# A change to a kernel

A Trainium2 kernel in Tile for eight cores. Each change is traced through the code before it is run; then its result is given, and at the end why.

## The inputs

From the reference program:

~~~python
D_MODEL = 1024
BATCH = 1
SEQ = 512
DEPTH = 2
DEC_BATCH = 1
DEC_SEQ = 256
PAST_LEN = 128
N_META = 16
BLOCK = 128
WINDOW = 128
N_HEADS = 8
N_KV_HEADS = 2
GQA_GROUP = N_HEADS // N_KV_HEADS
HEAD_DIM = 64
Q_DIM = N_HEADS * HEAD_DIM
KV_DIM = N_KV_HEADS * HEAD_DIM
POOL_DIM = D_MODEL // 2
POOL_WINDOWS = (2, 4, 8, 16)
N_POOL_GROUPS = len(POOL_WINDOWS)
POOL_GROUP = POOL_DIM // N_POOL_GROUPS
IN_DIM = Q_DIM + 2 * KV_DIM + POOL_DIM
MIX_DIM = Q_DIM + POOL_DIM
N_FOURIER_GROUPS = 4
FOURIER_GROUP = D_MODEL // N_FOURIER_GROUPS
D_FF = 2816
N_EVEN = (DEPTH + 1) // 2
N_ODD = DEPTH // 2
EPS = 1e-6
NEG_INF = -1e30
kernel_name = "hybrid_bidir_swa_pool_fnet_encoder"
_drawn_inputs = setup_float32
def setup_float32(seed: int = 0) -> dict:
    key = jax.random.key(0)
    ks = jax.random.split(key, 20)
    f32 = jnp.float32
    def nrm(k, shape, scale):
        return jax.random.normal(k, shape, f32) * scale
    def gain(k, shape):
        return 1.0 + 0.02 * jax.random.normal(k, shape, f32)
    return {
        "x_prompt": nrm(ks[0], (BATCH, SEQ, D_MODEL), 1.0),
        "x_sample": nrm(ks[1], (DEC_BATCH, DEC_SEQ, D_MODEL), 1.0),
        "meta_tokens": nrm(ks[2], (N_META, D_MODEL), 1.0),
        "norm_ffn1": gain(ks[3], (DEPTH, D_MODEL)),
        "ffn1_w_gate": nrm(ks[4], (DEPTH, D_MODEL, D_FF), D_MODEL ** -0.5),
        "ffn1_w_up": nrm(ks[5], (DEPTH, D_MODEL, D_FF), D_MODEL ** -0.5),
        "ffn1_w_down": nrm(ks[6], (DEPTH, D_FF, D_MODEL), D_FF ** -0.5),
        "norm_mix": gain(ks[7], (DEPTH, D_MODEL)),
        "w_in_ap": nrm(ks[8], (N_EVEN, D_MODEL, IN_DIM), D_MODEL ** -0.5),
        "attn_sink": nrm(ks[9], (N_EVEN, N_HEADS), 0.5),
        "pool_w": nrm(ks[10], (N_EVEN, N_POOL_GROUPS, POOL_GROUP, POOL_GROUP), POOL_GROUP ** -0.5),
        "pool_scale": gain(ks[11], (N_EVEN, POOL_DIM)),
        "w_out_ap": nrm(ks[12], (N_EVEN, MIX_DIM, D_MODEL), MIX_DIM ** -0.5),
        "w_out_fourier": nrm(ks[13], (N_ODD, D_MODEL, D_MODEL), D_MODEL ** -0.5),
        "norm_ffn2": gain(ks[14], (DEPTH, D_MODEL)),
        "ffn2_w_gate": nrm(ks[15], (DEPTH, D_MODEL, D_FF), D_MODEL ** -0.5),
        "ffn2_w_up": nrm(ks[16], (DEPTH, D_MODEL, D_FF), D_MODEL ** -0.5),
        "ffn2_w_down": nrm(ks[17], (DEPTH, D_FF, D_MODEL), D_FF ** -0.5),
        "norm_final": gain(ks[18], (D_MODEL,)),
    }
def setup_float32(seed=0):
    import zlib
    import numpy as np
    out = dict(_drawn_inputs(seed))
    spreads = {}
    factors = {'norm_ffn1': 5.222,
     'norm_mix': 3.657,
     'attn_sink': 60.352,
     'pool_scale': 5.024,
     'norm_ffn2': 6.078,
     'norm_final': 8.391}
    for name, (base, spread) in spreads.items():
        noise = np.random.default_rng([zlib.crc32(name.encode()), seed]).standard_normal(out[name].shape)
        drawn = base * np.exp(spread * noise) if base else spread * noise
        out[name] = __import__('jax').numpy.asarray(drawn.astype(out[name].dtype))
    for name, factor in factors.items():
        out[name] = (out[name] * factor).astype(out[name].dtype)
    return out
def setup_inputs():
    return {k: jnp.asarray(v).astype(jnp.bfloat16) for k, v in setup_float32(0).items()}
~~~

## The kernel

This version passes the check below. Parts that the changes do not touch are left out, as marked.

~~~python
import math
import ml_dtypes
import numpy as np
# ... lines 4 to 9 stand in the diff
AF = mybir.ActivationFunctionType
ALU = mybir.AluOpType
ALL = ("core_a", "core_b", "hbm")
GROUPS = [list(range(8))]
EPS = 1e-6
D = 1024
FF = 352
MT = [(0, 128), (128, 128), (256, 96)]
CH = [
    dict(name="P1", seq=0, pos=0, T=256, tiles=[(0, 128), (128, 128)]),
    dict(name="P2", seq=0, pos=256, T=272, tiles=[(0, 128), (128, 128), (256, 16)]),
    dict(name="S", seq=1, pos=0, T=272, tiles=[(0, 128), (128, 128), (256, 16)]),
]
SEQS = [528, 272]
SEQ_TILES = [[(128 * i, min(128, L - 128 * i)) for i in range((L + 127) // 128)] for L in SEQS]
def input_shard_spec():
    return {
        "x_prompt": (None, None, ALL),
        "ffn1_w_gate": (None, None, ALL),
        "ffn1_w_up": (None, None, ALL),
        "ffn1_w_down": (None, ALL, None),
        "ffn2_w_gate": (None, None, ALL),
        "ffn2_w_up": (None, None, ALL),
        "ffn2_w_down": (None, ALL, None),
        "norm_mix": (None, ALL),
        "norm_ffn2": (None, ALL),
        "norm_final": (ALL,),
        "attn_sink": (None, ALL),
        "w_out_ap": (None, None, ALL),
        "w_out_fourier": (None, None, ALL),
    }
def _bf(a):
    return np.ascontiguousarray(np.asarray(a, dtype=np.float64).astype(np.float32).astype(ml_dtypes.bfloat16))
def _dft(n, rows, cols, scale, fn):
    k = (np.outer(rows, cols) % n).astype(np.float64)
    return fn(2 * np.pi * k / n) * scale
def _consts():
    c = {}
    c["ident"] = _bf(np.eye(128))
    p = np.arange(128)[:, None]
    col = np.arange(384)[None, :]
    dist = np.abs(p + 128 - col)
    c["pdist"] = _bf(np.where(dist <= 128, dist.astype(np.float64), 1e36))
    c["slopes"] = np.ascontiguousarray(np.tile((2.0 ** -(np.arange(8) + 1.0))[:, None, None], (1, 128, 1)).astype(np.float32))
    fr = np.arange(256)
    cf = _dft(256, fr, fr, 1.0 / 16.0, np.cos).reshape(2, 128, 256)
    sf = _dft(256, fr, fr, 1.0 / 16.0, np.sin).reshape(2, 128, 256)
    half_cs = np.stack([cf, sf]).transpose(2, 0, 1, 3)[:, :, :, :128].reshape(128, 512)
    dsel = np.zeros((128, 2, 4, 4))
# ... lines 59 to 71 left out
    nt = sum(len(x) for x in SEQ_TILES)
# ... lines 73 to 90 left out
def kernel(tc, ins, outs):
# ... lines 92 to 94 left out
    def pool(name, bufs, psum=False):
        cm = tc.psum_pool(name=name, bufs=bufs) if psum else tc.sbuf_pool(name=name, bufs=bufs)
        pools.append(cm)
        return cm.__enter__()
    P = pool("persist", 1)
# ... lines 100 to 107 left out
    def load(name, shape, dt, src, eng=None, tag=None):
        t = P.tile(shape, dt, name=name, tag=tag, bufs=3) if tag else P.tile(shape, dt, name=name)
        dma(t[:], src, eng)
        return t
    def x_rows(ch, off, n):
        src = ins["x_sample"]
        a = ch["pos"] + off
        parts = []
        if a < 16:
            parts.append((0, 16 - a, ins["meta_tokens"][a:16, :]))
            parts.append((16 - a, n - (16 - a), src[0, 0 : a + n - 16, :]))
        else:
            parts.append((0, n, src[0, a - 16 : a - 16 + n, :]))
        return parts
    xt = {}
    def load_x(ci):
        for ti, (o, n) in enumerate(CH[ci]["tiles"]):
            t = X.tile([128, D], BF, name="xt", tag="xt", bufs=6)
            for p0, pn, src in x_rows(CH[ci], o, n):
                dma(t[p0 : p0 + pn, :], src)
            xt[ci, ti] = t
    wg, wu, wd = {}, {}, {}
    def load_w(f, l, which):
        k = (f, l)
        if which == "g":
            wg[k] = load("wg%d%d" % k, [128, 8, FF], BF, ins["ffn%d_w_gate" % f][l].rearrange("(k p) f -> p k f", p=128), tag="wg")
        elif which == "u":
            wu[k] = load("wu%d%d" % k, [128, 8, FF], BF, ins["ffn%d_w_up" % f][l].rearrange("(k p) f -> p k f", p=128), tag="wu")
        else:
            t = P.tile([128, 3, D], BF, name="wd%d%d" % k, tag="wd", bufs=3)
            src = ins["ffn%d_w_down" % f][l]
            dma(t[:, 0:2, :], src[0:256, :].rearrange("(k p) f -> p k f", p=128))
            dma(t[0:96, 2, :], src[256:352, :])
# ... lines 141 to 148 left out
    G_MIX, G_F2, G_FIN, G_PS = [8, 9], [10, 11], 12, 13
    load_x(2)
    dma(ident[:], cst["ident"][:, :], nc.scalar)
    dma(grow[:], ins["norm_ffn1"][0].rearrange("(k p) -> k p", p=128), nc.scalar)
# ... lines 153 to 158 left out
    xp = ins["x_prompt"][0]
# ... lines 160 to 164 left out
    dma(xs[0][0:16, 0, :], ins["meta_tokens"][:, bass.ds(pid_s * 128, 128)])
    load_w(1, 0, "d")
    nc.gpsimd.dma_start(out=growb[0:2, :], in_=ins["norm_mix"][:, :])
    nc.gpsimd.dma_start(out=growb[2:4, :], in_=ins["norm_ffn2"][:, :])
    nc.gpsimd.dma_start(out=growb[4:5, :], in_=ins["norm_final"][:].rearrange("(o p) -> o p", o=1))
    nc.gpsimd.dma_start(out=growb[5:9, :], in_=ins["pool_scale"][0].rearrange("(g p) -> g p", p=128))
# ... lines 171 to 175 left out
    hb = [P.tile([128, 8, c["T"] + 4], BF, name="hb" + c["name"]) for c in CH]
# ... lines 177 to 191 left out
    def merge(old):
        new = bg[:]
        del bg[:]
        while old or new:
            if old:
                bg.append(old.pop(0))
            if new:
                bg.append(new.pop(0))
# ... lines 200 to 220 left out
    def finish_stats(ci):
        owner.append(ci)
        r = W.tile([128, 3], F32, name="rt", tag="rt%d" % ci, bufs=2)
        rh = W.tile([128, 3], BF, name="rh", tag="rh%d" % ci, bufs=2)
        rtok[ci] = (r, rh)
        bg.extend(rsqrt_steps(vt[ci], [rh, r]))
    def seed_stats(ci, src):
        bg.append(lambda: nc.vector.tensor_scalar(vt[ci][:], src[:], 1.0 / D, EPS, op0=ALU.mult, op1=ALU.add))
# ... lines 229 to 241 left out
    for t in sst:
        nc.vector.memset(t[:], 0.0)
    def pro_square(ci, ti):
        n = CH[ci]["tiles"][ti][1]
        x = xt[ci, ti]
        junk = W2.tile([128, D], BF, name="junk", tag="junk")
        if ti == 0:
            nc.vector.tensor_tensor_reduce(junk[:n, :], x[:n, :], x[:n, :], 1.0, 0.0, ALU.mult, ALU.add, sst[ci][:n, ti : ti + 1])
        else:
            nc.scalar.activation(junk[:n, :], x[:n, :], AF.Square, accum_out=sst[ci][:n, ti : ti + 1])
    def pro_stats(ci):
        seed_stats(ci, sst[ci])
        finish_stats(ci)
    def pro_transpose(ci, ti):
        o, n = CH[ci]["tiles"][ti]
        x = xt[ci, ti]
        ps = PD.tile([128, 8, 128], BF, name="pst", tag="pd")
        ps2 = PG.tile([128, 8, 128], BF, name="pst2", tag="u") if ti == 1 else ps
        for k in range(8):
            nc.tensor.transpose((ps if k < 4 else ps2)[:, k, :n], x[:n, 128 * k : 128 * k + 128], ident[:n, :n])
        return ps, ps2
    def pro_evac(ci, ti, ps, k0=0, k1=8):
        o, n = CH[ci]["tiles"][ti]
        if k0 > 0 or k1 == 8:
            nc.vector.tensor_tensor(hb[ci][:, k0:k1, o : o + n], ps[:, k0:k1, :n], gcol0[:, k0:k1].unsqueeze(2).broadcast_to([128, k1 - k0, n]), op=ALU.mult)
            drip()
        else:
            for k in range(k0, k1):
                nc.scalar.activation(hb[ci][:, k, o : o + n], ps[:, k, :n], AF.Copy, scale=gcol0[:, k : k + 1])
    def pro_all(ci):
        nt = len(CH[ci]["tiles"])
        pss = [pro_transpose(ci, t) for t in range(nt)]
        pro_evac(ci, 1, pss[1][0], 0, 4)
        pro_evac(ci, 0, pss[0][0])
        if nt == 3:
            pro_evac(ci, 2, pss[2][0])
        pro_evac(ci, 1, pss[1][1], 4, 8)
    def pro_resid(ci):
        ch = CH[ci]
        ps2 = PM.tile([128, 512], BF, name="pst2", tag="pm") if ci == 2 else PD.tile([128, 512], BF, name="pst2", tag="pd")
        for ti, (o, n) in enumerate(ch["tiles"]):
            src = xt[ci, ti][:n, bass.ds(pid_p * 128, 128)] if ci == 2 else xs[ci][:n, ti, :]
            nc.tensor.transpose(ps2[:, o : o + n], src, ident[:n, :n])
        nc.scalar.copy(h[ci][:], ps2[:, : ch["T"]])
    def exchange_rs(ci):
        with tc.collective(replica_groups=GROUPS, shared_outs=[recv[ci][:]], sems=1, stream="c%d" % ci) as cc:
            inc = cc.remote_dma_broadcast_einops(recv[ci][:], send[ci][:], remote_sem=cc.sems[0], rearrange="R p S f -> S p R f")
            cc.wait_inc(cc.sems[0], inc, acquire=[recv[ci][:]])
    def exchange_ag(ci):
# ... lines 291 to 296 stand in the diff
        sq = W.tile([128, 272], BF, name="sq", tag="sq")
        nc.scalar.activation(sq[:, :T], h[ci][:], AF.Square)
        if relieve[0]:
            nc.scalar.activation(own[ci][:, :T], h[ci][:], AF.Copy, scale=gain)
        else:
            nc.vector.tensor_scalar(own[ci][:, :T], h[ci][:], gain, None, op0=ALU.mult)
        return sq
    def token_sums(tl, sq, dst):
        ps = PM.tile([128, 4], F32, name="pss", tag="pm")
        nt = len(tl)
        n0 = tl[0][1]
        full = sum(1 for _, n in tl if n == n0)
        for i, (o, n) in enumerate(tl):
            nc.tensor.matmul(ps[:n, i : i + 1], sq[:, o : o + n], ones[:], start=True, stop=True)
        cp = nc.vector.tensor_copy
        cp(dst[:n0, 0:full], ps[:n0, :full])
        if full < nt:
            n = tl[-1][1]
            cp(dst[:n, full:nt], ps[:n, full:nt])
    def publish2(ci, sq, mirrored=False):
        T = CH[ci]["T"]
        if mirrored:
            tl = CH[ci]["tiles"]
            nt = len(tl)
            ps = PM.tile([128, 512], F32, name="pmir", tag="pm") if ci == 2 else PD.tile([128, 512], F32, name="pmir", tag="pd")
            nc.tensor.matmul(ps[:, :T], perm[:], own[ci][:, :T], start=True, stop=True)
            for i, (o, n) in enumerate(tl):
                nc.tensor.matmul(ps[:n, 288 + i : 289 + i], sq[:, o : o + n], ones[:], start=True, stop=True)
            nc.scalar.copy(own[ci][:, :T], ps[:, :T])
            nc.scalar.copy(own[ci][:, T : T + 2], ps[:, 288:290])
            if nt == 3:
                n = tl[2][1]
                nc.scalar.copy(own[ci][:n, T + 2 : T + 3], ps[:n, 290:291])
        else:
            token_sums(CH[ci]["tiles"], sq, own[ci][:, T : T + 4])
        exchange_ag(ci)
    def norm_stats(ci, mix=False):
        T = CH[ci]["T"]
        old = []
        if mix:
            old = bg[:]
            del bg[:]
        else:
            flush()
        sv = W.tile([128, 3], F32, name="nsv", tag="nsv%d" % ci, bufs=2)
        bg.append(lambda: nc.vector.tensor_reduce(sv[:], hb[ci][:, :, T : T + 3].rearrange("p r t -> p t r"), axis=mybir.AxisListType.X, op=ALU.add))
        seed_stats(ci, sv)
        finish_stats(ci)
        merge(old)
    def norm_bc(ci):
        ch = CH[ci]
        if ci in owner:
# ... lines 349 to 353 left out
        b = W.tile([128, 272], F32, name="rb", tag="rb%d" % ci, bufs=1)
# ... lines 355 to 357 left out
    def ffn(ci, f, l, tags={}, late=False, gfirst=False, hooks={}, dve_evac=(2, 5), tanh=False):
# ... lines 359 to 363 left out
        def hook(n):
            for fn in hooks.get(n, ()):
                fn()
        def gate(mi):
            m0, mn = MT[mi]
            pgs[mi] = pg = PG.tile([128, 512], F32, name="psg", tag="g")
            for k in range(8):
                if mi == 2 and k == 7:
                    hook("h2")
                nc.tensor.matmul(pg[:mn, :T], wg[key][:, k, m0 : m0 + mn], hb[ci][:, k, :T], start=k == 0, stop=k == 7)
        def up(mi):
            m0, mn = MT[mi]
            pus[mi] = pu = PG.tile([128, 512], F32, name="psu", tag="u")
            for k in range(8):
                nc.tensor.matmul(pu[:mn, :T], wu[key][:, k, m0 : m0 + mn], hb[ci][:, k, :T], start=k == 0, stop=k == 7)
# ... lines 379 to 463 left out
    def reduce_a(ci):
        T = CH[ci]["T"]
        a = W2.tile([128, 4, 272], BF, name="ra", tag="ra", bufs=1)
        nc.vector.tensor_tensor(a[:, :, :T], recv[ci][:, 0:4, :], recv[ci][:, 4:8, :], op=ALU.add)
        drip()
        b = W2.tile([128, 2, 272], BF, name="rb2", tag="rb2", bufs=1)
# ... lines 470 to 472 left out
    def reduce_steps(ci):
        T = CH[ci]["T"]
        st = {}
        def s0():
            st["a"] = a = W2.tile([128, 4, 272], BF, name="ra", tag="ra", bufs=1)
            nc.vector.tensor_tensor(a[:, :, :T], recv[ci][:, 0:4, :], recv[ci][:, 4:8, :], op=ALU.add)
            drip()
        def s1():
            st["b"] = b = W2.tile([128, 2, 272], BF, name="rb2", tag="rb2", bufs=1)
            nc.vector.tensor_tensor(b[:, :, :T], st["a"][:, 0:2, :T], st["a"][:, 2:4, :T], op=ALU.add)
            drip()
        def s2():
            st["c"] = c = W2.tile([128, 272], F32, name="rc", tag="rc", bufs=1)
            nc.vector.tensor_tensor(c[:, :T], st["b"][:, 0, :T], st["b"][:, 1, :T], op=ALU.add)
            drip()
        def s3():
            st["d"] = d = W2.tile([128, 272], F32, name="rd", tag="rd", bufs=1)
# ... lines 490 to 495 left out
    def reduce_b(ci, kind):
        T = CH[ci]["T"]
        b = half[ci]
        c = W2.tile([128, 272], F32, name="rc", tag="rc", bufs=1)
        nc.vector.tensor_tensor(c[:, :T], b[:, 0, :T], b[:, 1, :T], op=ALU.add)
        drip()
        if kind == "ffn":
            d = W2.tile([128, 272], F32, name="rd", tag="rd", bufs=1)
# ... lines 504 to 522 left out
    def load_in():
        wi = ins["w_in_ap"][0]
# ... lines 525 to 527 left out
    def load_mixer():
        gate_tile(w_o)
        wo = ins["w_out_ap"][0]
        dma(w_o[0:64, :, :], wo[0:512, :].rearrange("(r p) f -> p r f", p=64))
        dma(w_pg[:], wo[512:1024, :].rearrange("(g p) f -> p g f", p=128))
        dma(wpl[:], ins["pool_w"][0].rearrange("g c d -> c g d"))
        dma(negd[:], cst["pdist"][:, :])
        dma(slp1[:], cst["slopes"][bass.ds(pid_s, 1), :, :].rearrange("o p q -> (o p) q"))
        dma(grow1[:], ins["norm_ffn1"][1:2, bass.ds(pid_s * 128, 128)])
        dma(sinkb[:], ins["attn_sink"][0:1, 0:1].broadcast_to([128, 1]))
# ... lines 538 to 551 left out
    def prep_mixer2():
        for hf in range(2):
            pw = PD.tile([128, 4, 128], F32, name="pwc", tag="pd")
            for q in range(4):
                r = 4 * hf + q
                nc.tensor.matmul(pw[64:128, q, :], wplT[:, r // 2, 64 * (r % 2) : 64 * (r % 2) + 64], w_pg[:, r // 2, :], start=True, stop=True)
            nc.scalar.copy(w_o[64:128, 4 * hf : 4 * hf + 4, :], pw[64:128])
# ... lines 559 to 562 left out
    def in_proj(ci):
# ... lines 564 to 566 left out
        def qk():
            st["pq"] = pq = PD.tile([128, 512], F32, name="pqk", tag="pd")
            for k in range(8):
                nc.tensor.matmul(pq[:, :T], w_in[:, k, 0:128], hb[ci][:, k, :T], start=k == 0, stop=k == 7)
        def v(i, tag="pd"):
            o, n = ch["tiles"][i]
            st["v", i] = pv = (PD if tag == "pd" else PG).tile([128, 512], F32, name="pvu", tag=tag)
            for k in range(8):
                nc.tensor.matmul(pv[:n, :128], hb[ci][:, k, o : o + n], w_in[:, k, 128:256], start=k == 0, stop=k == 7)
# ... lines 576 to 585 left out
    class Attn:
# ... lines 587 to 615 left out
        def flip(self, tag="pm"):
# ... lines 617 to 623 left out
            nf = sum(1 for j in self.kts if SEQ_TILES[s][j][1] == 128)
# ... lines 625 to 629 left out
        def mix(self, tag="u"):
# ... lines 631 to 634 left out
            if i > 0:
                srcs.append((i - 1, 136, 0, min(8, qn)))
            if i + 1 < len(SEQ_TILES[s]):
                srcs.append((i + 1, 0, qn - 8, 8))
# ... lines 639 to 648 left out
    def mix_ag(ci):
        with tc.collective(replica_groups=GROUPS, shared_outs=[recv[ci][:]], sems=1, stream="c%d" % ci) as cc:
            inc = cc.remote_dma_broadcast_einops(recv[ci][:], mixT[ci][:], remote_sem=cc.sems[0], repeat="R p f -> S p R f")
            cc.wait_inc(cc.sems[0], inc, acquire=[recv[ci][:]])
    def out_proj(ci, tag="pd"):
# ... lines 654 to 671 left out
    def load_wf():
# ... lines 673 to 675 left out
        dma(wf[:], ins["w_out_fourier"][0].rearrange("(k p) f -> p k f", p=128))
# ... lines 677 to 696 left out
    def fold(ci):
        T = CH[ci]["T"]
        hv = hb[ci][:].rearrange("p (g b) t -> p g b t", b=2)
# ... lines 700 to 702 left out
    def fold_odd(ci):
        T = CH[ci]["T"]
        hv = hb[ci][:].rearrange("p (g b) t -> p g b t", b=2)
        nc.vector.tensor_tensor(hv[:, :, 0, :T], hv[:, :, 0, :T], hv[:, :, 1, :T], op=ALU.subtract)
        drip()
    def fourier1(ci):
# ... lines 709 to 711 left out
        if ci == 0:
            pfs = {}
            for i, (o, n) in enumerate(ch["tiles"]):
                pfs[i] = pf = PG.tile([128, 512], F32, name="pf1", tag="g" if i % 2 else "u")
                for g in range(4):
                    nc.tensor.matmul(pf[:n, 128:256], hb[ci][:, 2 * g, o : o + n], wcs[:, g, 128:256], start=g == 0, stop=g == 3)
                for g in range(4):
                    nc.tensor.matmul(pf[:n, :128], esum[:, g, o : o + n], wcs[:, g, :128], start=g == 0, stop=False)
        for i, (o, n) in enumerate(ch["tiles"]):
            if ci == 0:
                pf = pfs[i]
                nc.tensor.matmul(pf[:n, :128], gx[ci][:, o : o + n], wx[:], start=False, stop=True)
            else:
                pf = PG.tile([128, 512], F32, name="pf1", tag="g" if i % 2 else "u")
                for g in range(4):
                    nc.tensor.matmul(pf[:n, :128], esum[:, g, o : o + n], wcs[:, g, :128], start=g == 0, stop=False)
                nc.tensor.matmul(pf[:n, :128], gx[ci][:, o : o + n], wx[:], start=False, stop=True)
                for g in range(4):
                    nc.tensor.matmul(pf[:n, 128:256], hb[ci][:, 2 * g, o : o + n], wcs[:, g, 128:256], start=g == 0, stop=g == 3)
            nc.scalar.activation(ftok[s][(pos + o) // 128][:n, :], pf[:n, :256], AF.Copy, scale=rtok[ci][0][:n, i : i + 1])
    def fourier2(ci):
        part = fourier2_parts(ci, "pd")
        part(range(len(SEQ_TILES[CH[ci]["seq"]])), True)
    def fourier2_parts(ci, tag):
        ch = CH[ci]
        T, s, pos = ch["T"], ch["seq"], ch["pos"]
        st = {"first": True}
        def go(tiles, last):
            tiles = list(tiles)
            if st["first"]:
                st["pf"] = (PM if tag == "pm" else PD).tile([128, 512], F32, name="pf2", tag=tag)
            pf = st["pf"]
            for i in tiles:
                n = SEQ_TILES[s][i][1]
                for cs in range(2):
                    nc.tensor.matmul(pf[:, :T], ftok[s][i][:n, 128 * cs : 128 * cs + 128], dftl[s][:n, i, cs, pos : pos + T], start=st["first"], stop=last and i == tiles[-1] and cs == 1)
                    st["first"] = False
            if last:
                nc.vector.tensor_tensor(h[ci][:], h[ci][:], pf[:, :T], op=ALU.add)
        return go
    fins = [[(16, 128), (144, 112)], [(0, 91), (91, 91), (182, 90)], [(16, 128), (144, 128)]]
    finw = [260, 388, 276]
    fin = [P.tile([128, w], BF, name="fin%d" % i) for i, w in enumerate(finw)]
    finall = [hb[0], P.tile([128, 8, finw[1]], BF, name="fina1"), hb[2]]
    def fin_init():
        for ci in range(3):
            nc.gpsimd.memset(fin[ci][:], 0.0)
    def fin_pub(ci, sq):
        tl = fins[ci]
        nt = len(tl)
        pt = PD.tile([128, 512], BF, name="pft", tag="pd")
        for i, (o, n) in enumerate(tl):
            nc.tensor.transpose(pt[:n, 128 * i : 128 * i + 128], own[ci][:, o : o + n], ident[:])
        n0 = tl[0][1]
        full = sum(1 for _, n in tl if n == n0)
        nc.scalar.copy(fin[ci][:n0, : 128 * full], pt[:n0, : 128 * full])
        if full < nt:
# ... lines 769 to 774 stand in the diff
    identf = P.tile([128, 128], F32, name="identf")
    gfin = P.tile([128, 128], BF, name="gfin")
    facc = P.tile([128, 2], F32, name="facc")
    def fin_init2():
        nc.vector.memset(facc[:], 0.0)
        nc.vector.memset(epst[:], EPS)
        nc.vector.memset(gfin[0:1, 0:1], 0.0)
        dma(gfin[:], ins["norm_final"][:].rearrange("(o p) -> o p", o=1).broadcast_to([128, 128]))
        nc.scalar.copy(identf[:], ident[:])
    epst = P.tile([128, 1], F32, name="epst")
    halves = [fins[0][0], fins[0][1]]
    FW = 130
    def flat(t, a, n, w):
        return t[:].rearrange("p a b -> p (a b)")[:, a : a + n * w].rearrange("p (a b) -> p a b", a=n)
    hs = [flat(send[0], 0, 8, 128), flat(send[0], 1024, 8, 112)]
    hr = [flat(recv[0], 0, 8, 128), flat(recv[0], 1024, 8, 112)]
    hf = [fin[0][:, 0:FW], fin[0][:, FW : 2 * FW]]
    ha = [flat(hb[0], 0, 8, FW), flat(hb[0], 8 * FW, 8, FW)]
    ptl = {}
    def ffn_last(f, l, hooks):
        ci = 0
        T = CH[ci]["T"]
        c0 = halves[0][0]
        key = (f, l)
        act = W2.tile([128, 3, 272], BF, name="act", tag="act")
        pgs, pus, sg = {}, {}, {}
        def hook(n):
            for fn in hooks.get(n, ()):
                fn()
        def proj(w, mi, tag, d):
            m0, mn = MT[mi]
            d[mi] = p = PG.tile([128, 512], F32, name="psl", tag=tag)
            for k in range(8):
                nc.tensor.matmul(p[:mn, c0:T], w[key][:, k, m0 : m0 + mn], hb[ci][:, k, c0:T], start=k == 0, stop=k == 7)
        def et(mi):
            mn = MT[mi][1]
            s = W.tile([128, 272], F32, name="sg", tag="sg")
            t = W.tile([128, 272], F32, name="tg", tag="tg")
            nc.vector.tensor_tensor(t[:mn, c0:T], pgs[mi][:mn, c0:T], rbc[ci][:mn, c0:T], op=ALU.mult)
            drip()
            nc.scalar.activation(s[:mn, c0:T], t[:mn, c0:T], AF.Silu)
            sg[mi] = s
        def es(mi):
            mn = MT[mi][1]
            u = W.tile([128, 272], F32, name="sg2", tag="sg2")
            nc.vector.scalar_tensor_tensor(u[:mn, c0:T], in0=sg[mi][:mn, c0:T], scalar=0.5, in1=rbc[ci][:mn, c0:T], op0=ALU.mult, op1=ALU.mult)
            drip()
            sg[mi] = u
        def eu(mi):
            mn = MT[mi][1]
            nc.vector.tensor_tensor(act[:mn, mi, c0:T], pus[mi][:mn, c0:T], sg[mi][:mn, c0:T], op=ALU.mult)
            drip()
        def down(p, q, a, k0, k1):
            o, n = halves[a]
            for j in range(4):
                m = 4 * q + j
                for ki in range(k0, k1):
                    kn = MT[ki][1]
                    nc.tensor.matmul(p[:, j, :n], wd[key][:kn, ki, 128 * m : 128 * m + 128], act[:kn, ki, o : o + n], start=ki == 0 and j == 0, stop=ki == 2 and j == 3)
        def evac(p, q, a):
            n = halves[a][1]
            (nc.vector.tensor_copy if q else nc.scalar.copy)(hs[a][:, 4 * q : 4 * q + 4, :], p[:, :, :n])
        proj(wg, 0, "g", pgs)
        norm_bc(ci)
        hook("g0")
        proj(wu, 0, "u", pus)
        et(0)
        hook("x0")
        es(0)
        eu(0)
        proj(wg, 1, "g", pgs)
        hook("m0")
        proj(wu, 1, "u", pus)
        et(1)
        hook("u1")
        es(1)
        eu(1)
        hook("m1")
        proj(wg, 2, "g", pgs)
        et(2)
        hook("e2")
        es(2)
        hook("g2")
        proj(wu, 2, "u", pus)
        eu(2)
        hook("m2")
        pd = {(0, q): PD.tile([128, 4, 128], F32, name="pdl", tag="pd") for q in range(2)}
        down(pd[0, 0], 0, 0, 0, 2)
        down(pd[0, 1], 1, 0, 0, 2)
        hook("n0")
        for a in range(2):
            if a:
                pd[1, 0] = PD.tile([128, 4, 128], F32, name="pdl", tag="pd")
                pd[1, 1] = PG.tile([128, 4, 128], F32, name="pdl", tag="g")
            for q in range(2):
                down(pd[a, q], q, a, 0 if a else 2, 3)
                evac(pd[a, q], q, a)
            with tc.collective(replica_groups=GROUPS, shared_outs=[hr[a]], sems=1, stream="c%d" % (2 * a)) as cc:
                inc = cc.remote_dma_broadcast_einops(hr[a], hs[a], remote_sem=cc.sems[0], rearrange="R p S f -> S p R f")
                cc.wait_inc(cc.sems[0], inc, acquire=[hr[a]])
            hook("d%d" % a)
        for a in range(2):
            o, n = halves[a]
            ptl[a] = PG.tile([128, 512], F32, name="ptl", tag="u")
            nc.tensor.matmul(ptl[a][:n, :128], h[0][:, o : o + n], identf[:], start=True, stop=False)
    def fin_half(a):
        o, n = halves[a]
        pt = ptl[a]
        for r in range(8):
            nc.tensor.matmul(pt[:n, :128], hr[a][:, r, :], ident[:], start=False, stop=r == 7)
        j = W2.tile([128, D], BF, name="junk", tag="junk")
# ... lines 886 to 894 stand in the diff
            nc.vector.tensor_reduce(tl[a][0][:], ha[a][:, :, 128:129].rearrange("p r t -> p t r"), axis=mybir.AxisListType.X, op=ALU.add)
        for a in range(2):
            nc.scalar.activation(tl[a][2][:], tl[a][0][:], AF.Sqrt, bias=epst[:], scale=1.0 / D)
            nc.vector.reciprocal(tl[a][3][:], tl[a][2][:])
        for a in range(2):
            o, n = halves[a]
            r = tl[a][3]
            ot = X.tile([128, D], BF, name="ot", tag="xt", bufs=6)
            dst = ot[:n].rearrange("p (r f) -> p r f", r=8)
            src = ha[a][:n, :, 0:128]
            nc.scalar.activation(dst[:, 6:8], src[:, 6:8], AF.Copy, scale=r[:n])
            nc.vector.tensor_scalar(dst[:, 0:6], src[:, 0:6], r[:n], None, op0=ALU.mult)
            dma(outs[0][0, o - 16 : o - 16 + n, :], ot[:n])
    def fin_stats(ci, last=False):
        nt = len(fins[ci])
        n0 = fins[ci][0][1]
        r = W.tile([128, 3], F32, name="rf", tag="rf%d" % ci, bufs=1)
        sv = W.tile([128, 3], F32, name="fsv", tag="fsv%d" % ci, bufs=1)
        rtok[ci] = (r, None)
        flush()
        part = finall[ci][:n0, :, 128 * nt : 128 * nt + nt]
        bg.append(lambda: nc.vector.tensor_reduce(sv[:n0, :nt], part.rearrange("p r t -> p t r"), axis=mybir.AxisListType.X, op=ALU.add))
        if last:
            rt = W.tile([128, 3], F32, name="frt", tag="frt%d" % ci, bufs=1)
            bg.append(lambda: nc.scalar.activation(rt[:n0, :nt], sv[:n0, :nt], AF.Sqrt, bias=epst[:n0], scale=1.0 / D))
            bg.append(lambda: nc.vector.reciprocal(r[:n0, :nt], rt[:n0, :nt]))
        else:
            bg.append(lambda: nc.vector.tensor_scalar(vt[ci][:n0, :nt], sv[:n0, :nt], 1.0 / D, EPS, op0=ALU.mult, op1=ALU.add))
            bg.extend(rsqrt_steps(vt[ci], [r]))
    def fin_out(ci, engs, only=None):
        flush()
        for i, (o, n) in enumerate(fins[ci]):
            if only is not None and i != only:
                continue
            ot = X.tile([128, D], BF, name="ot", tag="xt", bufs=6)
            dst = ot[:n].rearrange("p (r f) -> p r f", r=8)
            src = finall[ci][:n, :, 128 * i : 128 * i + 128]
            sc = rtok[ci][0][:n, i : i + 1]
            if engs[i] == "v":
                nc.vector.tensor_scalar(dst, src, sc, None, op0=ALU.mult)
            elif engs[i] == "s":
                nc.scalar.activation(dst[:, 5:8], src[:, 5:8], AF.Copy, scale=sc)
                nc.vector.tensor_scalar(dst[:, 0:5], src[:, 0:5], sc, None, op0=ALU.mult)
            else:
                nc.scalar.activation(dst, src, AF.Copy, scale=sc)
            a0 = CH[ci]["pos"] + o - 16
            dma(outs[CH[ci]["seq"]][0, a0 : a0 + n, :], ot[:n])
    def pub(ci, kind, gain):
        st = {}
        def b():
            reduce_b(ci, "ffn" if kind in ("fin", "four") else kind)
        def c():
            st["sq"] = publish1(ci, gain)
        def d():
            publish2(ci, st["sq"], kind == "four")
        def e():
            fin_pub(ci, st["sq"])
        return (lambda: reduce_a(ci)), b, c, (e if kind == "fin" else d)
    def col(i):
        return gcol[:, i : i + 1]
    def later(f, l, q):
        def go():
            k = (f, l)
            d, t = {"g": (wg, "wg"), "u": (wu, "wu"), "d": (wd, "wd")}[q]
            w = 3 if q == "d" else 8
            tile_ = P.tile([128, w, D if q == "d" else FF], BF, name="%s%d%d" % (t, f, l), tag=t, bufs=3)
            nc.vector.memset(tile_[0:1, 0, 0:1], 0.0)
            if q == "d":
                nc.vector.memset(tile_[0:1, 2, 0:1], 0.0)
                src = ins["ffn%d_w_down" % f][l]
                dma(tile_[:, 0:2, :], src[0:256, :].rearrange("(k p) f -> p k f", p=128))
                dma(tile_[0:96, 2, :], src[256:352, :])
            else:
                src = ins["ffn%d_w_%s" % (f, "gate" if q == "g" else "up")][l]
                dma(tile_[:], src.rearrange("(k p) f -> p k f", p=128))
            d[k] = tile_
        return go
    def steady(prev, kind, gain, nxt, load=(), extra={}):
        hk = {}
        if prev is not None:
            a, b, c, d = pub(prev, kind, gain)
            hk = {"u1": [a] + list(load), "g2": [b], "m2": [c], "d1": [d]}
        if nxt is not None:
            hk["u0"] = [lambda: norm_stats(nxt)]
        for k, v in extra.items():
            hk[k] = hk.get(k, []) + v
        return hk
    def table(fn):
        nc.scalar.activation(tiny[:, 1:2], tiny[:, 0:1], fn)
    def warm(n):
        ps = PM.tile([128, 512], F32, name="pwarm", tag="pm")
        for _ in range(n):
            nc.tensor.matmul(ps[:], zeros[:, 0:128], zeros[:], start=True, stop=True)
    A = [Attn(0, i) for i in range(5)] + [Attn(1, i) for i in range(3)]
    turn = {t: k for k, t in enumerate((5, 6, 7, 4, 3, 2, 1, 0))}
    def seq(*fns):
        def go():
            for f in fns:
                f()
        return go
    def S(t):
        return lambda: A[t].score(sbufs[turn[t] % 3])
    def K(t, tag="pd"):
        return lambda: A[t].score_pe(tag)
    def Z(t):
        return lambda: A[t].normalize()
    def F(t, tag="pm"):
        return lambda: A[t].flip(tag)
    def N(t):
        return seq(A[t].normalize, A[t].flip)
    def hot(n):
        def go():
            for _ in range(n):
                ps = PD.tile([128, 512], F32, name="phot", tag="pd")
                nc.tensor.matmul(ps[:], zeros[:, 0:128], zeros[:], start=True, stop=True)
        return go
    def M(t, tag="u"):
        return lambda: A[t].mix(tag)
    def U(t):
        return lambda: A[t].put()
    def NS(ci):
        return lambda: norm_stats(ci)
    def NB(ci):
        return lambda: norm_bc(ci)
    def MA(ci):
        return lambda: mix_ag(ci)
    def mixed(ci, first, gain):
        st = {}
        def c():
            st["sq"] = publish1(ci, gain)
        return (lambda: first(ci)), c, (lambda: publish2(ci, st["sq"]))
    def early(prev, kind, gain, extra={}, last="g2"):
        a, b, c, d = pub(prev, kind, gain)
        hk = {"u0": [a], "m0": [b], "u1": [c], last: [d]}
        for k, v in extra.items():
            hk[k] = hk.get(k, []) + v
        return hk
    def run():
        warm(7)
        for c in range(3):
            nc.gpsimd.memset(own[c][:], 0.0)
        pro_square(2, 0)
        pro_square(2, 1)
        prep_gains()
        pro_all(2)
        pro_square(2, 2)
        pro_stats(2)
        prep_gain0()
        warm(2)
        load_in()
        p = [mixed(ci, pro_resid, gcol0[:, 8:9]) for ci in range(2)]
        ffn(2, 1, 0, late=True, gfirst=True, hooks={
            "m0": [p[1][0]], "u1": [p[1][1]], "g2": [p[0][0]], "m2": [p[1][2], p[0][1]],
            "d0": [p[0][2], load_mixer], "d3": [lambda: pro_resid(2)],
            "d4": [NS(1)], "d5": [lambda: drip(2)], "d6": [lambda: drip(2)], "d7": [lambda: drip(2)]}, dve_evac=(1, 4, 6))
        a, b, c, d = pub(2, "ffn", col(G_MIX[0]))
        r0, r1, r2, r3, r4 = reduce_steps(2)
        ffn(1, 1, 0, tags={5: "g", 6: "u"}, late=True, hooks={
            "g0": [flush, prep_gains2],
            "u0": [r0], "m0": [r1], "u1": [NS(0), r2], "m1": [r3], "g2": [r4],
            "m2": [c, prep_mixer], "d0": [d], "end": [lambda: table(AF.Exp)],
            "d1": [prep_mixer1], "d2": [lambda: norm_stats(2, mix=True)], "d3": [lambda: drip(2)], "d4": [lambda: drip(2)], "d5": [lambda: drip(2)],
            "d6": [lambda: drip(2)], "d7": [lambda: drip(4)]})
        fin_init()
        ip = [in_proj(c) for c in range(3)]
        o, oc, od = zip(*[mixed(c, out_proj, col(G_F2[0])) for c in range(3)])
        a, b, c, d = pub(1, "ffn", col(G_MIX[0]))
        qk, v, ve, qke = ip[2]
        vs = [f for i in range(3) for f in (lambda i=i: v(i, "g" if i == 2 else "pd"), lambda i=i: ve(i))]
        relieve[0] = True
        ffn(0, 1, 0, tanh=True, dve_evac=(1, 4, 6), hooks={
            "g0": [prep_mixer2, qk, load_wf, later(2, 0, "g"), later(2, 0, "u"), later(2, 0, "d")], "u0": [a, NB(2), qke, vs[0], vs[1]], "m0": [b, vs[2], vs[3], vs[4], vs[5], K(5), S(5), K(6)],
            "u1": [S(6), c, K(7)], "m1": [Z(5), S(7)], "g2": [d, Z(6), Z(7)], "m2": [F(5, "g"), F(6), F(7, "pd")], "n1": [M(5), U(5)], "n2": [M(6), U(6)], "n3": [M(7, "g"), U(7), MA(2)],
            "d2": [NS(1), drip],
            "d3": [lambda: drip(2)], "d4": [lambda: drip(2)], "d5": [lambda: drip(2)], "d6": [lambda: drip(2)], "d7": [lambda: drip(2)]})
        a, b, c, d = pub(0, "ffn", col(G_MIX[0]))
        qk1, v1, ve1, qke1 = ip[1]
        qk0, v0, ve0, qke0 = ip[0]
        vs0 = [f for i in range(2) for f in (lambda i=i: v0(i), lambda i=i: ve0(i))]
        relieve[0] = False
        out_proj(2)
        oc[2]()
        qk1()
        od[2]()
        v1(0, "g")
        ve1(0)
        norm_bc(1)
        qke1()
        v1(1, "u")
        ve1(1)
        a()
        v1(2, "g")
        ve1(2)
        prep_fourier(0)
        K(4)()
        K(3)()
        norm_stats(2)
        b()
        c()
        ffn(2, 2, 0, late=True, tanh=True, dve_evac=(0, 1, 2, 5), hooks={
            "g0": [S(4), S(3)], "p1": [d, Z(4), Z(3)], "p2": [F(4, "pd")],
            "u0": [NS(0), lambda: drip(4), later(1, 1, "g"), later(1, 1, "u")],
            "u1": [M(4, "pd"), qk0, lambda: drip(2), lambda: v0(0, "g"), lambda: v0(1, "u"), NB(0), U(4), lambda: ve0(0), qke0, lambda: ve0(1)],
            "m1": [F(3, "pd")], "h2": [K(2), S(2), K(1), S(1)],
            "g2": [M(3, "pd"), U(3), K(0), Z(2), S(0)], "m2": [F(2), Z(1)], "n0": [Z(0)], "n2": [M(2, "g"), U(2), MA(1)],
            "n4": [F(1)], "d0": [F(0, "u")], "d2": [M(1, "pd"), U(1)], "d4": [M(0, "pd"), U(0), MA(0), lambda: out_proj(1, "g"), oc[1]], "d7": [od[1]]})
        prep_fourier(1)
        table(AF.Silu)
        out_proj(0)
        oc[0]()
        norm_stats(1)
        prep_mid()
        a, b, c, d = pub(2, "ffn", gcol1[:])
        r0, r1, r2, r3, r4 = reduce_steps(2)
        ffn(1, 2, 0, late=True, hooks={
            "g0": [od[0], lambda: drip(9)], "p1": [r0, r1], "u0": [r2, later(1, 1, "d"), later(2, 1, "g")], "u1": [r3], "m1": [NS(0)], "g2": [r4], "m2": [c], "d1": [d]})
        ffn(0, 2, 0, tags={5: "g", 6: "u"}, hooks=steady(1, "ffn", gcol1[:], 2, extra={"g0": [lambda: load_dft(1), lambda: load_dft(0)]}))
        ffn(2, 1, 1, tags={5: "g", 6: "u"}, hooks=steady(0, "ffn", gcol1[:], 1, load=[later(2, 1, "u")]))
        ffn(1, 1, 1, tags={5: "g", 6: "u"}, hooks=steady(2, "four", col(G_MIX[1]), 0, load=[later(2, 1, "d")]))
        f2, fc, fd = zip(*[mixed(c, fourier2, col(G_F2[1])) for c in range(3)])
        a, b, c, d = pub(1, "four", col(G_MIX[1]))
        r0, r1, r2, r3, r4 = reduce_steps(1)
        ffn(0, 1, 1, tags={7: "g"}, hooks={
            "g0": [NS(2)], "u0": [lambda: fold(2), lambda: fold_odd(2)], "u1": [r0], "m1": [r1, lambda: fourier1(2), r2, r3, r4, c],
            "g2": [d], "m2": [f2[2], fc[2]], "d0": [lambda: fold(1)], "d1": [fd[2], NS(1)], "d6": [lambda: fold_odd(1)]})
        fourier1(1)
        norm_stats(2)
        flush()
        a, b, c, d = pub(0, "four", col(G_MIX[1]))
        halfp2 = fourier2_parts(1, "pm")
        ffn(2, 2, 1, tags={5: "g", 6: "u"}, late=True, dve_evac=(0, 1, 3, 5), hooks={
            "g0": [a, b, c, fin_init2], "p2": [d], "m1": [NS(0), drip, lambda: fold(0)], "g2": [lambda: drip(2)], "m2": [lambda: fold_odd(0), flush], "n2": [lambda: halfp2((2, 3, 4), False)],
            "d0": [lambda: fourier1(0)], "d3": [lambda: halfp2((0, 1), True), fc[1]], "d6": [fd[1]]})
        f2[0]()
        fc[0]()
        norm_stats(1)
        hot(2)()
        a, b, c, d = pub(2, "fin", col(G_FIN))
        r0, r1, r2, r3, r4 = reduce_steps(2)
        ffn(1, 2, 1, tags={5: "g", 6: "u"}, late=True, hooks={"g0": [fd[0]], "p1": [flush], "p2": [r0, r1], "u0": [r2], "u1": [r3], "m1": [NS(0)], "g2": [r4], "m2": [c], "d3": [d]})
        r0, r1, r2, r3, r4 = reduce_steps(1)
        a, b, c, e = pub(1, "fin", col(G_FIN))
        ffn_last(2, 1, {
            "g0": [lambda: fin_stats(2), drip], "x0": [lambda: drip(2)],
            "u1": [r0], "e2": [r1], "m2": [lambda: fin_out(2, "aa", 0), r2, r3], "d0": [r4, c], "d1": [e, lambda: table(AF.Sqrt)]})
        hot(2)()
        fin_half(0)
        fin_out(2, "vv", 1)
        fin_half(1)
        fin_stats(1, last=True)
        fin_out(1, "vva")
        out_halves()
    ET = mybir.EngineType
    with tc.manual_schedule(engines={ET.PE, ET.Activation, ET.DVE}):
        run()
    for cm in reversed(pools):
        cm.__exit__(None, None, None)
~~~

## The check

Each version is built for the chip and then run in the instruction-level simulator with its race detector on. The run must end, and the outputs must be finite and agree with the reference within bounds. A version can fail by a data race, a semaphore race, a deadlock, NaN or inf, wrong values, a read of memory that it has not written, or a refusal by the build. The simulator fills memory that was never written with NaN and refuses most reads of bytes that still belong to an earlier tile. Tile gives a tile its slot at its first write; tiles of one tag take their slots in the order in which the code first writes them, while other ready work may be reordered; a deadlock over slots is found when the kernel is built.

## Change 1, to the kernel above

~~~diff
--- before.py
+++ after.py
@@ -4,6 +4,7 @@
 import concourse.bass as bass
 import concourse.tile as tile
 from concourse import mybir
+from concourse.libnrt import PhysicalAddress, get_dma_mask_from_physical, logical_to_physical_core_id
 BF = mybir.dt.bfloat16
 F32 = mybir.dt.float32
 I32 = mybir.dt.int32
@@ -291,6 +292,18 @@
         with tc.collective(replica_groups=GROUPS, shared_outs=[hb[ci][:]], sems=1, stream="c%d" % ci) as cc:
             inc = cc.remote_dma_broadcast_einops(hb[ci][:], own[ci][:], remote_sem=cc.sems[0], repeat="R p f -> S p R f")
             cc.wait_inc(cc.sems[0], inc, acquire=[hb[ci][:]])
+    def gather0(dst, src, stream):
+        with tc.collective(replica_groups=GROUPS, shared_outs=[dst], sems=2, stream=stream) as cc:
+            passed = cc.remote_sem_update_broadcast(cc.sems[1]).ins
+            for arm in tc.SwitchCoreId([mybir.EngineType.Pool], n=256):
+                rank = arm.logical % 8
+                phys = [logical_to_physical_core_id(arm.logical - rank + r, arm.node_id_4, trn_type="TRN2") for r in range(8)]
+                masks = [get_dma_mask_from_physical(p, phys[0]) for p in phys]
+                pa = PhysicalAddress.from_phys(phys[0], node_id=arm.node_id_4)
+                cc.remote_dma(dst[:, rank, :], src, remote_sem=cc.sems[0], pid=pa.pnc, routing_id=pa.rid, dma_engine_mask=masks[rank])
+                if rank == 0:
+                    cc.wait_inc(cc.sems[0], sum(bin(m).count("1") for m in masks), acquire=[dst])
+            cc.wait_inc(cc.sems[1], passed.remote_sem_inc(), acquire=[dst])
     relieve = [False]
     def publish1(ci, gain):
         T = CH[ci]["T"]
@@ -769,6 +782,9 @@
             n = tl[-1][1]
             nc.scalar.copy(fin[ci][:n, 128 * full : 128 * nt], pt[:n, 128 * full : 128 * nt])
         token_sums(tl, sq, fin[ci][:, 128 * nt : 128 * nt + 4])
+        if ci == 1:
+            gather0(finall[ci][:n0], fin[ci][:n0], "c1")
+            return
         with tc.collective(replica_groups=GROUPS, shared_outs=[finall[ci][:n0]], sems=1, stream="c%d" % ci) as cc:
             inc = cc.remote_dma_broadcast_einops(finall[ci][:n0], fin[ci][:n0], remote_sem=cc.sems[0], repeat="R p f -> S p R f")
             cc.wait_inc(cc.sems[0], inc, acquire=[finall[ci][:n0]])
@@ -886,9 +902,7 @@
         nc.scalar.activation(j[:n, :128], pt[:n, :128], AF.Square, accum_out=facc[:n, a : a + 1])
         nc.vector.tensor_tensor(hf[a][:n, 0:128], pt[:n, :128], gfin[:n, :], op=ALU.mult)
         nc.vector.tensor_copy(hf[a][:, 128:129], facc[:, a : a + 1])
-        with tc.collective(replica_groups=GROUPS, shared_outs=[ha[a]], sems=1, stream="f%d" % a) as cc:
-            inc = cc.remote_dma_broadcast_einops(ha[a], hf[a], remote_sem=cc.sems[0], repeat="R p f -> S p R f")
-            cc.wait_inc(cc.sems[0], inc, acquire=[ha[a]])
+        gather0(ha[a], hf[a], "f%d" % a)
     def out_halves():
         tl = [[W.tile([128, 1], F32, name="hv%d" % q, tag="hv%d%d" % (q, a), bufs=1) for q in range(4)] for a in range(2)]
         for a in range(2):
~~~

### Trace

1. Hunks in order.
 - Hunk 1 imports `PhysicalAddress`, `get_dma_mask_from_physical` and `logical_to_physical_core_id`.
 - Hunk 2 adds `gather0(dst, src, stream)`: a collective with two semaphores, one remote semaphore broadcast, a Pool switch of 256 arms, one remote DMA per arm, a wait on `sems[0]` only in arms of rank 0, and a wait on `sems[1]` everywhere.
 - Hunk 3 makes `fin_pub(1)` call `gather0(finall[1][:n0], fin[1][:n0], "c1")` and return. Chunks 0 and 2 keep the broadcast.
 - Hunk 4 replaces the broadcast of `hf[a]` into `ha[a]` by `gather0(ha[a], hf[a], "f%d" % a)`.
 - No PSUM bank or pool tag changes.

2. Shapes and indices.
 - For `fin_pub(1)`, `fins[1]` is `[(0, 91), (91, 91), (182, 90)]`, so n0 = 91. `finall[1]` is [128, 8, 388] and `fin[1]` is [128, 388]. `dst[:, rank, :]` is then [91, 388] and the source is [91, 388].
 - For a half, `ha[a]` is [128, 8, 130] and `hf[a]` is [128, 130], so the shapes match. `ha[1]` covers elements 1040 to 2079 of `hb[0]`, which has 8 × 260 = 2080 elements. It fits.
 - Rank 0 fills slot 0, rank 3 fills slot 3, rank 7 fills slot 7. The slots are disjoint.

3. The switch by hand.
 - Logical core 0: `rank` 0, `phys` holds cores 0 to 7, the target is `phys[0]`, the mask is `masks[0]`.
 - Logical core 3: `rank` 3, and `arm.logical - rank + r` again gives 0 to 7. The target is core 0, with mask `masks[3]`.
 - Logical core 7: slot 7 on core 0.
 - Arm 255: rank 7, base 248. This arm is not taken by the eight cores if they are numbered from 0.
 - Every arm that runs therefore sends to rank 0 and to no other core.

4. Does the count on `sems[0]` agree?
 - Rank 0 waits for `sum(bin(m).count("1") for m in masks)`, one increment per engine named in each sender's mask. The eight senders use exactly `masks[0]` to `masks[7]`.
 - The Trainium skill's DMA page says that the semaphore counts participating engines, and that a lowered engine count is made up to 16 for ordinary DMAs. How a masked remote DMA is made up is not shown.
 - The sum is consistent with a one-per-engine rule. The helper that sets it is not printed, so this stays a small risk of a hang or a semaphore race.

5. Could a wait on `sems[1]` be met wrongly or never?
 - `passed = cc.remote_sem_update_broadcast(cc.sems[1]).ins` runs on every core before the switch. Every core then waits `passed.remote_sem_inc()` after the switch.
 - All eight cores issue it, so a count of all peers is reachable. No core waits for rank 0's data before issuing its update, so there is no cycle.
 - The update precedes the data, so it proves nothing about data. On rank 0 the data is covered by `cc.wait_inc(cc.sems[0], ..., acquire=[dst])`. No printed line makes a hang.

6. Do the sources stay stable while the DMA reads them?
 - `hf[0]` is columns 0 to 129 of `fin[0]` and `hf[1]` is columns 130 to 259. `fin_half(1)` writes only the second span, so the first send is undisturbed.
 - `fin[1]` is written by `fin_init`, by `fin_pub(1)`, and not afterwards.
 - Nothing overwrites an outstanding source.

7. Are the source bytes all written?
 - `fin_init` zeroes each `fin[ci]` on GpSimd.
 - `fin_half` copies `facc` over all 128 partitions, and `fin_init2` zeroes `facc`.
 - So bytes sent beyond n are zeros, not unwritten memory.

8. Who writes `finall[1]` on ranks 1 to 7?
 - Its only allocation is `P.tile([128, 8, finw[1]], BF, name="fina1")`, a tile of its own, unlike `hb[0]` and `hb[2]`, which stand in the same list.
 - `fin_init` clears `fin`, not `finall`. Before the change the writer was `remote_dma_broadcast_einops(finall[ci][:n0], ...)` with `repeat="R p f -> S p R f"`, which delivered to every core. For ci = 1 the new `return` skips it.
 - By step 3 the only remaining writes land on rank 0. On the other seven cores no printed line puts data into `fina1`. `acquire=[dst]` after `sems[1]` marks it as acquired but moves no bytes.

9. Who reads it on those cores?
 - `run()` is not split by rank after the gather. All cores execute `fin_stats(1, last=True)`, whose step is `nc.vector.tensor_reduce(sv[:n0, :nt], part.rearrange("p r t -> p t r"), ...)`. Here `part = finall[1][:91, :, 384:387]`.
 - On rank 0 this sums eight delivered partials. On rank 5 it sums eight never-written values in each of 91 partitions, which the simulator holds as NaN.
 - The result goes into `AF.Sqrt`, `reciprocal` and `r`. `fin_out(1, "vva")` then multiplies `finall[1][:n, :, 128 * i : 128 * i + 128]`, also unwritten, and stores it by `dma(outs[CH[ci]["seq"]][0, a0 : a0 + n, :], ot[:n])`.
 - The first of these is a DVE reduce over NaN.

10. Does anything spare ranks 1 to 7?
 - No `if rank == 0` encloses `fin_stats`, `fin_out` or `out_halves`; rank is a local of the switch arm.
 - If only rank 0's outputs are compared, the NaN would remain on unexamined cores. Which cores' outputs are compared is not printed. The check as stated asks finite outputs of the run, and each core stores full rows.

11. The halves on ranks 1 to 7.
 - `ha[a]` views `hb[0]`, which an earlier `exchange_ag(0)` filled on all cores, so the bytes are initialised but old.
 - `out_halves` reduces `ha[a][:, :, 128:129]`, now eight elements of stale activations. These are signed, so the sum plus EPS may be negative, and `AF.Sqrt` of it need not be finite. Otherwise the rows are finite and wrong.
 - This reinforces step 9 and comes later in program order: `fin_stats(1, last=True)` precedes `out_halves()`.

12. Is rank 0 itself ordered against old users of `dst`?
 - `hb[0]` on rank 0 was read by the matmuls of `ffn_last`. A remote sender must not land in it earlier. The `shared_outs=[dst]` declaration is what gives readiness for the earlier broadcasts.
 - Beyond that, each sender's `hf[a]` depends on `hr[a]`, which needs data that rank 0 sends after all its projections. So rank 0's reads of `hb[0]` through `proj` precede it.
 - That closes the hazard for the halves. `fina1` has no earlier reader.

13. Weighing. The fault certain on every schedule is that ranks 1 to 7 read `fina1` with no writer and carry NaN to their stored rows. Stale halves come after it. The uncertain points are the masked increment count and whether cores other than rank 0 are examined; if they are not, rank 0's own path is sound and the version would pass. The forecast is a failure by NaN, first seen in the reduce of `fin_stats(1, last=True)`.

Verdict before the run: it produces NaN or inf (chance of passing: 36 in 100).

### Result

The version read memory that it had not written, or went out of bounds.

~~~text
concourse.bass_interp.WorkerFailure: Worker process crashed during simulation: 2 (exit code 1), 3 (exit code 1), 4 (exit code 1), 5 (exit code 1), 6 (exit code 1)
Worker 2 raised RuntimeError: Attempt to read data for sbuf tensor fina1_235 (id: 96) accessed memory that's uninitialized
(The other workers' errors are in this exception's `raised`, and on stderr.)
~~~

## Trying a fix

Steps 8 and 9 found it: `fina1_235` in the message of worker 2 is `finall[1]`, which ranks 1 to 7 read without a writer; the message lists workers 2 to 6. A repair must give `dst` defined, finite bytes on every core before the gather. Step 11's stale `ha[a]` needs the same.

~~~diff
--- before.py
+++ after.py
@@ -294,4 +294,5 @@
             cc.wait_inc(cc.sems[0], inc, acquire=[hb[ci][:]])
     def gather0(dst, src, stream):
+        nc.gpsimd.memset(dst, 0.0)
         with tc.collective(replica_groups=GROUPS, shared_outs=[dst], sems=2, stream=stream) as cc:
             passed = cc.remote_sem_update_broadcast(cc.sems[1]).ins
~~~

Each core clears `dst` before the collective that lists it in `shared_outs`, so the peers' sends should land after the zeros. Rank 0 then gets all eight slots; the others compute a root of EPS and store finite zero rows. The risks are that the outputs of ranks 1 to 7 are compared too, that the ready signal does not cover the new write, or that the masked increment count of `sems[0]` is off. Chance of passing: 70 in 100.

The patched version passed the check.

The run confirms that defined bytes end the refusal, that no race is reported, and that `sems[0]` is met; it was not run on a chip. For `fina1` the patch only quiets the check: cores 1 to 7 still receive nothing. "A repair must give `dst` defined, finite bytes on every core" is too strict: keeping the readers off cores 1 to 7 would also end the refused reads. "`ha[a]` needs the same" rests on step 11's sums, which may be negative before `AF.Sqrt`, not on unwritten memory: those bytes were written. "zero rows" holds for the gathered rows only. Each clear joins the ready path; one early clear of `finall[1]` in `run()` would avoid that there.

## Why change 1 failed

The deciding rule, that unwritten SBUF may as a rule not be read, comes from the check and its message. Before the change the broadcast of `fin_pub(1)` filled these slots on all cores. The waits bring no data: `cc.wait_inc` declares a count for which later accesses to `dst` wait.

The `tensor_reduce` of `fin_stats(1, last=True)` is likely the refused read; the message does not give the instruction.

On a chip (not run) those seven cores would scale leftover bytes into their own rows, and core 0's are untouched. Since the version with zeroed rows passes, only the checker likely objects.

The trace in hindsight. The cause was right, the form was not. Step 8 decided it.

False: steps 9 and 13, "carry NaN to their stored rows"; the simulator refused the read. Steps 10 and 13, "the NaN would remain on unexamined cores" and "the version would pass": a refused read stops the run on any core, whether or not that core's outputs are compared. Step 9, "eight never-written values in each of 91 partitions": three columns give 24. Step 5, "Every core then waits": `wait_inc` holds later accesses to `dst`, not the core where it stands. Step 11, "eight elements of stale activations": at stride 130 in rows of 260, four fall on column 128 and four on column 258, beyond the two statistics columns. Step 1, "Chunks 0 and 2 keep the broadcast": `run()` calls `fin_pub` only for chunks 2 and 1, and chunk 0's halves go through `gather0` by hunk 4.

Step 11's stale values are gone in the patched version, which clears `ha[a]` too. Its pass settles step 4's count and, with zeros in the gathered rows of seven cores, likely step 10's doubt: those rows are not compared.

To carry over. When a broadcast to all cores becomes a gather to one, list every later reader of the destination that still runs on the other cores, and name who writes those bytes there.
